# A change to a kernel

A Trainium2 kernel in raw Bass. Each change is traced through the code before it is run; then its result is given, and at the end why.

## The inputs

From the reference program:

~~~python
D_MODEL = 1024
BATCH = 1
SEQ = 128
DEPTH = 1
DEC_BATCH = 1
DEC_SEQ = 1024
PAST_LEN = 128
GRID_W = 64
FOURIER_GROUPS = 4
FOURIER_WIDTH = D_MODEL // 4
FOURIER_GROUP_DIM = FOURIER_WIDTH // FOURIER_GROUPS
POOL_WINDOWS = (2, 4, 8, 16)
POOL_WIDTH = D_MODEL // 4
POOL_GROUP_DIM = POOL_WIDTH // len(POOL_WINDOWS)
MLSTM_HEADS = 4
MLSTM_WIDTH = D_MODEL // 2
MLSTM_HEAD_DIM = MLSTM_WIDTH // MLSTM_HEADS
MLSTM_CHUNK = 64
N_DIR = 2
N_BRANCH = 3
N_GATE_COLS = N_DIR * 2 * MLSTM_HEADS
D_FF = -(-8 * D_MODEL // (3 * 256)) * 256
IN_WIDTHS = (FOURIER_WIDTH, POOL_WIDTH, MLSTM_WIDTH, MLSTM_WIDTH, MLSTM_WIDTH, MLSTM_WIDTH, N_GATE_COLS, N_BRANCH * D_MODEL)
IN_SPLITS = tuple(sum(IN_WIDTHS[:i + 1]) for i in range(len(IN_WIDTHS) - 1))
D_IN = sum(IN_WIDTHS)
RMS_EPS = 1e-6
POS_BASE = 10000.0
kernel_name = 'hybrid_fourier_pool_mlstm_flow_step'
_drawn_inputs = setup_inputs
def setup_inputs(seed: int = 0) -> dict:
    key = jax.random.key(seed)
    ks = jax.random.split(key, 20)
    H, DH = MLSTM_HEADS, MLSTM_HEAD_DIM
    nrm = jax.random.normal
    gate_base = jnp.stack([jnp.zeros((H,), jnp.float32), jnp.linspace(3.0, 6.0, H, dtype=jnp.float32)])
    return {
        'x_prompt': nrm(ks[0], (BATCH, SEQ, D_MODEL), jnp.float32),
        'x_sample': nrm(ks[1], (DEC_BATCH, DEC_SEQ, D_MODEL), jnp.float32),
        'state_C': 0.3 * nrm(ks[2], (DEC_BATCH, DEPTH, N_DIR, H, DH, DH), jnp.float32),
        'state_n': 0.3 * nrm(ks[3], (DEC_BATCH, DEPTH, N_DIR, H, DH), jnp.float32),
        'state_m': nrm(ks[4], (DEC_BATCH, DEPTH, N_DIR, H), jnp.float32),
        'c': nrm(ks[5], (DEC_BATCH, D_MODEL), jnp.float32),
        'c_ctx': nrm(ks[6], (D_MODEL,), jnp.float32),
        'w_ada': 0.5 * D_MODEL ** -0.5 * nrm(ks[7], (DEPTH, D_MODEL, 6 * D_MODEL), jnp.float32),
        'b_ada': 0.02 * nrm(ks[8], (DEPTH, 6 * D_MODEL), jnp.float32),
        'norm_g': 1.0 + 0.05 * nrm(ks[9], (DEPTH, 4, D_MODEL), jnp.float32),
        'w_in': D_MODEL ** -0.5 * nrm(ks[10], (DEPTH, D_MODEL, D_IN), jnp.float32),
        'b_gate': gate_base[None, None] + 0.1 * nrm(ks[11], (DEPTH, N_DIR, 2, H), jnp.float32),
        'w_proj_f': FOURIER_WIDTH ** -0.5 * nrm(ks[12], (DEPTH, FOURIER_WIDTH, D_MODEL), jnp.float32),
        'w_pool': POOL_GROUP_DIM ** -0.5 * nrm(ks[13], (DEPTH, len(POOL_WINDOWS), POOL_GROUP_DIM, POOL_GROUP_DIM), jnp.float32),
        'pool_scale': 1.0 + 0.1 * nrm(ks[14], (DEPTH, POOL_WIDTH), jnp.float32),
        'w_proj_p': POOL_WIDTH ** -0.5 * nrm(ks[15], (DEPTH, POOL_WIDTH, D_MODEL), jnp.float32),
        'w_proj_m': MLSTM_WIDTH ** -0.5 * nrm(ks[16], (DEPTH, MLSTM_WIDTH, D_MODEL), jnp.float32),
        'w_out': D_MODEL ** -0.5 * nrm(ks[17], (DEPTH, D_MODEL, D_MODEL), jnp.float32),
        'w_ffn_in': D_MODEL ** -0.5 * nrm(ks[18], (DEPTH, D_MODEL, 2 * D_FF), jnp.float32),
        'w_ffn_out': D_FF ** -0.5 * nrm(ks[19], (DEPTH, D_FF, D_MODEL), jnp.float32),
    }
def setup_inputs(seed=0):
    import zlib
    import numpy as np
    out = dict(_drawn_inputs(seed))
    spreads = {}
    factors = {'pool_scale': 4.319, 'state_C': 2.851, 'state_m': 2.821}
    for name, (base, spread) in spreads.items():
        noise = np.random.default_rng([zlib.crc32(name.encode()), seed]).standard_normal(out[name].shape)
        drawn = base * np.exp(spread * noise) if base else spread * noise
        out[name] = __import__('jax').numpy.asarray(drawn.astype(out[name].dtype))
    for name, factor in factors.items():
        out[name] = (out[name] * factor).astype(out[name].dtype)
    return out
~~~

## The kernel

This version passes the check below. Parts that the changes do not touch are left out, as marked.

~~~python
from contextlib import ExitStack
import concourse.bass as bass
import numpy as np
from concourse import mybir
F32 = mybir.dt.float32
F32R = mybir.dt.float32r
ACT = mybir.ActivationFunctionType
ALU = mybir.AluOpType
AX = mybir.AxisListType
P = 128
D = 1024
KT = D // P
LAT, CTX = 1024, 128
T = LAT + CTX
NT = T // P
GW = 384
NG = T // GW
# ... lines 18 to 23 left out
DFF = 2816
FT = DFF // P
# ... lines 26 to 41 left out
ZA_UNITS = 4
# ... lines 43 to 46 left out
U_ZB = U_F + F_UNITS
U_E = U_ZB + Z2_UNITS - ZA_UNITS
# ... lines 49 to 53 left out
Z_COUNT = Z1_UNITS + 1 + Z2_UNITS
# ... lines 55 to 63 left out
E_UNITS = 2 * KT
FO_K = (8, 7, 7)
MG, MX = 3, 2
KH = KT // 2
PAIRS, LATE = FT, 3
U_FF = U_E + NG * E_UNITS
U_FO = U_FF + 2 * PAIRS + 2 * LATE
U_END = U_FO + NG * FT
W_OUT = Z_COUNT + KT
W_FI = Z_COUNT + E_UNITS
W_FO = W_FI + 2 * FT
FO_TAIL = FT - 3
# ... lines 76 to 85 stand in the diff
_at = 0
for _name, _w in (("pos_r", 4 * 16), ("pos_c", 4 * 64), ("sum2", 2), ("rev", P), ("tri_f", P), ("tri_b", P), ("last", P), ("first", P), ("mask_f", P),
                  ("mask_b", P), ("pool", 8 * P), ("cb", 2 * P)):
    CB[_name] = slice(_at, _at + _w)
# ... lines 90 to 143 left out
def build(nc, x_prompt, x_sample, state_C, state_n, state_m, vectors, w_ada, w_stream, b_gate, w_pool,
          k_base, k_cst, k_dft, y_prompt, y_sample, new_C, new_n, new_m):
    z_dram = nc.dram_tensor("z_scratch", (Z1_UNITS + Z2_UNITS, P, T), F32).ap()
    mix_dram = nc.dram_tensor("mix_scratch", (KT, P, T), F32).ap()
# ... lines 148 to 153 left out
    with ExitStack() as top:
        def sb(stack, name, shape, dt=F32):
            return stack.enter_context(nc.sbuf_tensor(name, shape, dt))
# ... lines 157 to 161 left out
        def sem(name):
            return top.enter_context(nc.semaphore(name))
        ps = top.enter_context(nc.psum_tensor("bank", [P, 8, 512], F32))
        bank = [ps[:, i] for i in range(8)]
# ... lines 166 to 175 left out
        stat = sb(top, "stat", [P, NT, 6])
# ... lines 177 to 227 left out
        bg = sb(s2, "bg", [P, NGC])
        sm = sb(s2, "sm", [P, 2, H])
# ... lines 230 to 237 stand in the diff
        rows_m = sb(s2, "rows_m", [NJ, 2, P])
        g_rows = sb(s2, "g_rows", [2 * NJ, P])
        s2p = ExitStack()
        m_st = sb(s2p, "m_st", [P, 2, GW])
        pT = sb(s2p, "pT", [P, 2, GW])
        s2p.close()
        s2m = ExitStack()
# ... lines 245 to 276 left out
        s3b.close()
        S_hi1 = sb(s3, "S_hi1", [P, 4, 512], F32R)
        S_raw1, S_lo1 = raw_and_low(s3, "S1", [P, 4, 512])
        s1b = sb(s3, "s1b", [P, 2, GW])
        v1 = sb(s3, "v1", [P, GW])
        v2 = sb(s3, "v2", [P, GW])
# ... lines 283 to 289 stand in the diff
        S_hi, S_lo, S_raw = (S_hi0, S_hi1), (S_lo0, S_lo1), (S_raw0, S_raw1)
        s3t = ExitStack()
        B_hi, B_lo, B_raw = {}, {}, {}
        B_hi["B11"] = sb(s3t, "B11_hi", [P, KH, GW], F32R)
        B_lo["B11"] = sb(s3t, "B11_lo", [P, KH, GW], F32R)
        B_hi["B21"] = sb(s3t, "B21_hi", [P, KH, GW], F32R)
# ... lines 296 to 306 stand in the diff
        f_hi = sb(s3o, "f_hi", [P, FR, GW], F32R)
        f_raw, f_lo = raw_and_low(s3o, "f", [P, FR, GW])
# ... lines 309 to 315 stand in the diff
        mx_in = sb(s3m, "mx_in", [P, MX, GW])
        mx_hi = sb(s3m, "mx_hi", [P, KT, GW], F32R)
        mx_lo = sb(s3m, "mx_lo", [P, KT, GW], F32R)
        s3m.close()
        B_hi["T4"] = sb(s3, "T4_hi", [P, KH, GW], F32R)
# ... lines 321 to 324 left out
        s_whi, s_wlo, s_unit = sem("w_hi_ready"), sem("w_lo_ready"), sem("unit_multiplied")
# ... lines 326 to 338 left out
        s_zst = [sem(f"z_stored{i}") for i in range(2)]
# ... lines 340 to 355 left out
        s_qk, s_int, s_iev, s_t, s_e, s_p, s_wv, s_intra, s_kvm, s_num, s_den, s_hd, s_cup = (
# ... lines 357 to 360 left out
        s_hst = [sem(f"h_stored{i}") for i in range(2)]
        s_hl = [sem(f"h_and_o_landed{i}") for i in range(2)]
        s_hs, s_ht, s_ho = sem("h_summed"), sem("h_transposed"), sem("h_gated")
        s_host = [sem(f"hm_stored{i}") for i in range(2)]
        s_new = sem("new_state_stored")
        s_mx = [sem(f"mx_landed{i}") for i in range(MX)]
        s_mxh, s_mxl = sem("mx_high"), sem("mx_low")
        s_mg = [sem(f"merge_landed{i}") for i in range(MG)]
        s_ym, s_ya, s_yh, s_yl = (sem(n) for n in ("branches_gated", "y_summed", "y_high", "y_low"))
        s_g1 = sem("gain1_landed")
        s_pl, s_xp = sem("pos_landed"), sem("pos_added")
        s_yt, s_ystat, s_yscale, s_x1, s_xstat, s_xrc, s_xh, s_xtt, s_h2r = (
# ... lines 373 to 381 left out
        s_fh, s_flo = sem("f_high"), sem("f_low")
# ... lines 383 to 388 stand in the diff
        def residue(g):
            return 2 - g
        def position(m):
            return 3 * (m // 3) + CHAIN[m % 3]
        def tile_at(q):
            return residue(q // 3) + 3 * (q % 3)
        def kind_of(q):
            return int(tile_at(q) == NT - 1)
# ... lines 397 to 408 left out
        def unit_done(eng, n):
            if not isinstance(n, int) or n < U_FF:
                eng.wait_ge(s_unit, n + 1)
            elif n >= U_FO:
                eng.wait_ge(s_unit, n - (U_FO - U_FF) + 1)
            elif (n - U_FF) // 2 < LATE:
                eng.wait_ge(s_prod, product_done((n - U_FF) // 2, 4))
            else:
                eng.wait_ge(s_pc, 2 * plain_index((n - U_FF) // 2 % PAIRS) + 2)
# ... lines 418 to 460 left out
        def _(sp):
# ... lines 462 to 532 left out
            for n in range(U_E, U_END):
# ... lines 534 to 546 left out
                else:
# ... lines 548 to 551 left out
                    if n >= U_FO + 2:
                        f_load(n - U_FO - 2)
                    if u == 10:
                        for q in range(3 * ((n - U_FO) // FT), 3 * ((n - U_FO) // FT) + 3):
# ... lines 556 to 561 stand in the diff
                pe.wait_ge(s_wlo, split_index(n) + 1)
# ... lines 563 to 567 left out
            def ada_unit(n, n0, part, b, before):
# ... lines 569 to 576 left out
                m.then_inc(s_unit, 1)
# ... lines 578 to 725 left out
            flat, half = "p d c h -> p (d c h)", "p c h -> p (c h)"
# ... lines 727 to 834 left out
            def e1(g):
                for c in range(KT):
                    n = U_E + g * E_UNITS + c
                    b0 = 3 - 3 * (c % 2)
                    unit_ready(n)
                    if c >= 2:
                        pe.wait_ge(s_ym, KT * g + c - 1)
                    elif g:
                        pe.wait_ge(s_yscale, 2 * (3 * g - 2 + c - 1) + 2)
                    elif c:
                        pe.wait_ge(s_zev, 3 * Z_COUNT)
                    else:
                        pe.wait_ge(s_ho, NT)
                        pe.wait_ge(s_num, 2 * NT)
                        pe.wait_ge(s_cup, 2 * NT)
                    for b, ks in enumerate(((0, 1), (2, 3), (4, 5, 6, 7))):
                        for k in ks:
                            if c == 0:
                                pe.wait_ge(s_mxl, KT * g + k + 1)
                            wh, wl = W(n % SPL, k)
# ... lines 855 to 861 stand in the diff
                if m:
                    pe.wait_ge(s_h2r, m)
                pe.wait_ge(s_xh, m + 1)
                for k in range(KT):
                    t = pe.transpose(bank[6 + k // KH][:, ktile(k % KH)], tb[:, m % 3, ktile(k)], ident)
                t.then_inc(s_xtt, 1)
            def e2(g):
                def piece(k, t):
                    n = U_E + g * E_UNITS + KT + k
                    for half in range(2):
                        r = slice(512 * half, 512 * half + 512)
# ... lines 873 to 890 stand in the diff
                            unit_ready(U_E + g * E_UNITS + KT + k)
                            pe.wait_ge(s_yl, KT * g + k + 1)
                        m = piece(k, t)
                        if t == CHAIN[-1] and k < KT - 1:
                            m.then_inc(s_unit, 1)
                    m.then_inc(s_unit if t == CHAIN[-1] else s_yt, 1)
            def product(j, i):
                a, b = pair_units(j)
                par, x = j % 2, PRODUCTS.index(i)
                out = product_bank(j, i)
                if i == 4:
# ... lines 902 to 912 stand in the diff
                        pe.wait_ge(s_bl, 6)
                    elif i != 2:
                        pe.wait_ge(s_tl, {6: 3, 5: 2, 7: 4, 3: 1, 4: 5}[i])
                if i == 1:
                    unit_ready(a)
# ... lines 918 to 964 left out
            def fo(g):
                def piece(u, t):
                    n, v, q = U_FO + FT * g + u, FT * g + u, 3 * g + t
                    for half in range(2):
                        r = slice(512 * half, 512 * half + 512)
                        m = mm3(pe, bank[2 * (q % 4) + half][:, :], f_hi[:, v % FR, ktile(t)], f_lo[:, v % FR, ktile(t)],
                                w_hi[:, n % SPL, r], w_lo[:, n % SPL, r], u == 0, u == FT - 1)
                    return m
# ... lines 973 to 1005 left out
        def _(act):
# ... lines 1007 to 1099 left out
            def mixers():
# ... lines 1101 to 1120 left out
                for what in GATE_PHASE:
# ... lines 1122 to 1131 left out
                    elif what == "G1":
                        act.wait_ge(s_gd, GD_ABS)
                        act.activation(lse[:].rearrange(flat), absf[:].rearrange(flat), ACT.Exp, scale=-1.0).then_inc(s_ga, 1)
                        act.wait_ge(s_ga, 1)
                        act.activation(lse[:].rearrange(flat), lse[:].rearrange(flat), ACT.Ln, bias=1.0).then_inc(s_ga, 1)
# ... lines 1137 to 1144 left out
                for part in range(2 * NG):
                    zi = ZI_H + part // NG
# ... lines 1147 to 1152 stand in the diff
                x = i * 2 + d
                c = chunk(i, d)
# ... lines 1155 to 1158 left out
                act.copy(sdec_now[:, d], grow(sdec, d, c)).then_inc(s_sn, 1)
# ... lines 1160 to 1166 left out
                                       ACT.Copy, scale=sdec_now[:, d, h:h + 1])
                m.then_inc(s_iev, 1)
# ... lines 1169 to 1188 stand in the diff
                    act.wait_ge(s_unit, U_E + E_UNITS * (x // KT))
                act.copy(yy_hi[:, x % KT], ya[:, x % 2]).then_inc(s_yh, 1)
            def root(m, col, out):
                return act.activation(stat[:, m, out:out + 1], stat[:, m, col:col + 1], ACT.Sqrt, bias=eps[:, 0:1],
                                      scale=(0.25 if col == 0 else 1.0) / D)
            def y_square(m):
# ... lines 1195 to 1201 left out
                act.activation(tb[:, m % 3].rearrange("p (b n) -> p b n", b=2), ps[:, b:b + 2, :], ACT.Square,
                               accum_out=stat[:, m, 0:1]).then_inc(s_ystat, 1)
                act.wait_ge(s_ystat, 2 * (m) + 1)
                root(m, 0, 1).then_inc(s_ystat, 1)
            def x_square(m):
                act.wait_ge(s_x1, m + 1)
                act.activation(tb[:, m % 3], xt[:, m % 3], ACT.Square, accum_out=stat[:, m, 2:3]).then_inc(s_xstat, 1)
                act.wait_ge(s_xstat, 2 * (m) + 1)
                root(m, 2, 3).then_inc(s_xstat, 1)
            def x_norm(m):
                act.wait_ge(s_xrc, m + 1)
                act.activation(tb[:, m % 3], xt[:, m % 3], ACT.Copy, scale=stat[:, m, 3:4]).then_inc(s_xh, 1)
            def h2_out(m):
                g, t = m // 3, CHAIN[m % 3]
                col = kind_of(position(m))
                act.wait_ge(s_xtt, m + 1)
                if m == 0:
# ... lines 1219 to 1224 stand in the diff
                        act.wait_ge(s_x1s[i], 16 * NG)
                for k in range(KT):
                    if g == 0:
                        out = hraw[:, k]
                    elif g == 1:
                        out = B_raw["T3" if k < KH else "B22"][:, k % KH, ktile(t)]
                    else:
                        out = c_raw[:, k, ktile(t)]
                    i = act.activation(out, bank[6 + k // KH][:, ktile(k % KH)], ACT.Identity,
                                       bias=mod[:, 3 * KT + k, col:col + 1], scale=A2[:, k, col:col + 1])
                i.then_inc(s_h2r, 1)
                if g == 0:
                    act.wait_ge(s_h2r, m + 1)
# ... lines 1238 to 1251 stand in the diff
                    split(n + AHEAD, n + AHEAD)
                    if g:
# ... lines 1254 to 1260 left out
                        elif c == 2:
                            x_norm(m + 1)
# ... lines 1263 to 1278 stand in the diff
                    if k == E2_TAIL + 1:
                        y_square(3 * g)
# ... lines 1281 to 1288 left out
            def t_high(i):
                name = ("B22", "T1", "T2", "T3", "T4")[i]
                if i == 0:
                    act.wait_ge(s_h2r, 6)
                    act.wait_ge(s_unit, U_E + E_UNITS * (NG - 1) + KT)
                else:
                    act.wait_ge(s_tw, (0, 2, 3, 4, 6)[i])
                if name == "T4":
                    act.wait_ge(s_yl, NG * KT)
                act.copy(B_hi[name][:], B_raw[name][:]).then_inc(s_th, 1)
# ... lines 1299 to 1306 stand in the diff
                        act.wait_ge(s_prod, product_done(j - 2, 3))
                    act.copy(S_hi[j % 2][:, i], S_raw[j % 2][:, i]).then_inc(s_Sh, 1)
# ... lines 1309 to 1314 left out
            def fi():
                for j in range(PAIRS):
                    par = j % 2
# ... lines 1318 to 1320 left out
                    if j >= 2:
                        act.wait_ge(s_pv, vector_step(j - 2, "f1"))
                    act.copy(s1b[:, par], product_bank(j, 1)[:, 0:GW]).then_inc(s_pact, 1)
# ... lines 1324 to 1339 left out
                    act.activation(s1b[:, par], s1b[:, par], ACT.Silu).then_inc(s_pact, 1)
# ... lines 1341 to 1348 left out
                    act.wait_ge(s_pv, vector_step(j, "c12"))
# ... lines 1350 to 1354 left out
                        third_silu(j)
                for j in range(LATE):
# ... lines 1357 to 1364 stand in the diff
                if v >= FR:
                    unit_done(act, U_FO + v - FR)
                act.copy(f_hi[:, v % FR], f_raw[:, v % FR]).then_inc(s_fh, 1)
            def o_square(q):
                if q % 3 == 2:
# ... lines 1370 to 1379 stand in the diff
            def fo(g):
                for u in range(FT):
                    v = FT * g + u
# ... lines 1383 to 1386 left out
                        o_square(3 * g + 1)
                    if v == 0:
# ... lines 1389 to 1396 stand in the diff
            start()
            project()
# ... lines 1399 to 1406 left out
        def _(dve):
# ... lines 1408 to 1412 left out
            def x_evac(c):
                for half in range(2):
                    dve.wait_ge(s_xt, 2 * c + half + 1)
                    ps = bank[2 * (c % 2) + half][:, :].rearrange("p (k r w) -> p k r w", k=4, r=2)
# ... lines 1417 to 1469 left out
            def gates(step):
                flat, half = "p d c h -> p (d c h)", "p c h -> p (c h)"
# ... lines 1472 to 1536 left out
            def mixers():
# ... lines 1538 to 1552 left out
                half = LAT // 2
# ... lines 1554 to 1640 left out
            def h_gate(n):
                dve.wait_ge(s_ht, n + 1)
                o = o_sb[:, n % 2].rearrange("p h t -> p (h t)")
                dve.tensor_tensor(o, o, bank[3][:, :], ALU.mult).then_inc(s_ho, 1)
            def mlstm():
# ... lines 1646 to 1651 left out
                for part in range(2 * NG):
# ... lines 1653 to 1659 left out
                    for k in MX_PARTS[part]:
# ... lines 1661 to 1667 stand in the diff
                dve.tensor_tensor(yy_lo[:, x % KT], ya[:, x % 2], yy_hi[:, x % KT].bitcast(F32),
                                  ALU.subtract).then_inc(s_yl, 1)
            def y_scale(m):
                b, q = Y_BANK[CHAIN[m % 3]], position(m)
                dve.wait_ge(s_ystat, 2 * (m) + 2)
                dve.reciprocal(stat[:, m, 1:2], stat[:, m, 1:2]).then_inc(s_yscale, 1)
                dve.wait_ge(s_yscale, 2 * (m) + 1)
                dve.wait_ge(s_g1, 32)
                gains = G1cx if kind_of(q) else G1bc
                dve.scalar_tensor_tensor(tb[:, m % 3].rearrange("p (b n) -> p b n", b=2), ps[:, b:b + 2, :],
                                         stat[:, m, 1:2], gains[:].rearrange("p (b n) -> p b n", b=2), ALU.mult,
                                         ALU.mult).then_inc(s_yscale, 1)
            def x_add(m):
                dve.wait_ge(s_yscale, 2 * (m) + 2)
                dve.wait_ge(s_xl[m % 3], 16 * (NT + m // 3 + 1))
                dve.wait_ge(s_xp, pos_adds(m))
                dve.tensor_tensor(xt[:, m % 3], xt[:, m % 3], tb[:, m % 3], ALU.add).then_inc(s_x1, 1)
# ... lines 1685 to 1693 left out
            def e1(g):
                for c in range(KT):
                    x = KT * g + c
                    n = U_E + g * E_UNITS + c
                    b0 = 3 - 3 * (c % 2)
# ... lines 1699 to 1710 left out
                    elif g and c == 3:
# ... lines 1712 to 1722 stand in the diff
                    b_low(2)
            def t_step(i):
# ... lines 1725 to 1727 left out
                B11l, B21l = (B_lo[n][:].bitcast(F32) for n in ("B11", "B21"))
# ... lines 1729 to 1734 stand in the diff
                dve.tensor_tensor(out, a, b, op).then_inc(s_tw, 1)
# ... lines 1736 to 1769 left out
            def third_f(j):
# ... lines 1771 to 1775 left out
                dve.tensor_tensor(fp[:, :], sap[:, :], bank[7][:, 0:GW], ALU.mult).then_inc(s_fp, 1)
            def fi():
                for j in range(PAIRS):
                    par = j % 2
                    def add(name, out, a, i, *after):
                        dve.wait_ge(s_prod, product_done(j, i))
                        for step in after:
                            dve.wait_ge(s_pv, vector_step(j, step))
                        dve.tensor_tensor(out, a, product_bank(j, i)[:, 0:GW], ALU.add).then_inc(s_pv, 1)
# ... lines 1785 to 1788 left out
                    dve.wait_ge(s_pact, scalar_step(j, "s1"))
# ... lines 1790 to 1795 stand in the diff
                    split(ahead[1], ahead[1])
# ... lines 1797 to 1801 left out
                    add("c22", v2[:, :], v1[:, :], 7, "t")
# ... lines 1803 to 1810 stand in the diff
                    add("c12", v1[:, :], v1[:, :], 3)
# ... lines 1812 to 1819 left out
                    dve.wait_ge(s_pv, vector_step(j, "c21"))
# ... lines 1821 to 1823 left out
                    dve.tensor_tensor(c21[:, :], s1b[:, par], u2[:, :], ALU.mult).then_inc(s_pv, 1)
                    dve.wait_ge(s_pact, scalar_step(j, "sa2"))
                    dve.wait_ge(s_pv, vector_step(j, "c22"))
                    dve.tensor_tensor(v2[:, :], v1[:, :], v2[:, :], ALU.mult).then_inc(s_pv, 1)
                    if j >= LATE:
                        third_f(j)
                for j in range(LATE):
# ... lines 1831 to 1871 stand in the diff
            dve.wait_ge(s_vec, 1)
# ... lines 1873 to 1875 left out
            def x_norm(g):
                r = slice(g * GW, (g + 1) * GW)
                dve.wait_ge(s_xroot, g + 1)
                dve.reciprocal(rstd1[:, r], rstd1[:, r]).then_inc(s_xrstd, 1)
                dve.wait_ge(s_xrstd, g + 1)
                dve.tensor_tensor(xn[:, :, r], xT[:, :, r], b3(rstd1[:, r], KT), ALU.mult).then_inc(s_xn, 1)
            def start():
                for c in range(NT):
                    if c < NT - 1:
                        x_evac(c)
                    else:
                        for half in range(2):
                            dve.wait_ge(s_xt, 2 * c + half + 1)
# ... lines 1889 to 1917 left out
        def _(pool):
# ... lines 1919 to 2009 left out
            def hm_load(n):
# ... lines 2011 to 2015 left out
                if n >= 2:
                    pool.wait_ge(s_host[n % 2], 16 * (n // 2))
                pool.dma_start(o_sb[:, n % 2], z_dram[16:20, :, t].rearrange("a p t -> p a t")).then_inc(s_hl[n % 2], 16)
            def hm_store(n):
                c = HM_TILES[n]
# ... lines 2021 to 2031 stand in the diff
                    ml_load(i, d, False)
                if i == 2 or i >= 6:
                    for d in range(2):
                        pool.wait_ge(s_hst[d], 16 * i)
# ... lines 2036 to 2056 left out
            for d in range(2):
                pool.dma_start(new_C[0, 0, d].rearrange("h k v -> k h v"), st_ctx[:, d, :, 0:DH]).then_inc(s_new, 16)
# ... lines 2059 to 2066 left out
            for d in range(2):
                pool.dma_start(new_n[0, 0, d].rearrange("h k -> k h"), st_ctx[:, d, :, DH], allow_slow_non_contiguous=True).then_inc(s_new, 16)
            pool.dma_start(new_m[0], mnew[0:1, :, NT - 1]).then_inc(s_new, 16)
            for u in range(2):
                pool.wait_ge(s_host[u], 16 * (5 - u))
            pool.wait_ge(s_unit, U_E)
            for u in range(2):
                pool.wait_ge(s_zst[u], 8 * (Z_COUNT - 1))
# ... lines 2075 to 2093 stand in the diff
            def x_load(m):
                tok = tile_at(position(m)) * P
# ... lines 2096 to 2098 left out
                src = x_prompt[0] if kind_of(position(m)) else x_sample[0, tok:tok + P, :]
                pool.dma_start(xt[:, m % 3], src).then_inc(s_xl[m % 3], 16)
            def pos_load(m):
# ... lines 2102 to 2107 left out
                pool.dma_start(hraw[:].rearrange("p k n -> p (k n)"),
                               k_dft[F_UNITS + tile_at(position(m))]).then_inc(s_pl, 16)
            def pos_add(m):
# ... lines 2111 to 2114 left out
                pool.tensor_tensor(xt[:, m % 3], xt[:, m % 3], hraw[:].rearrange("p k n -> p (k n)"),
                                   ALU.add).then_inc(s_xp, 1)
            def e2(g):
                for m in range(3 * g, 3 * g + 3):
# ... lines 2119 to 2139 stand in the diff
                    pool.wait_ge(s_prod, product_done(j - 2, 3))
                out = S_raw[j % 2]
                A11, A12 = raw[:, a % RAW, 0:512], raw[:, a % RAW, 512:D]
                A21, A22 = raw[:, b % RAW, 0:512], raw[:, b % RAW, 512:D]
                pool.tensor_tensor(out[:, 0], A21, A22, ALU.add).then_inc(s_S, 1)
                pool.wait_ge(s_S, 4 * j + 1)
                pool.tensor_tensor(out[:, 1], out[:, 0], A11, ALU.subtract).then_inc(s_S, 1)
                pool.tensor_tensor(out[:, 2], A11, A21, ALU.subtract).then_inc(s_S, 1)
                pool.wait_ge(s_S, 4 * j + 2)
                pool.tensor_tensor(out[:, 3], A12, out[:, 1], ALU.subtract).then_inc(s_S, 1)
# ... lines 2150 to 2152 left out
            def fi():
# ... lines 2154 to 2166 left out
                for kind in range(2):
                    pool.dma_start(G2bc[:, kind], tab_dram[2 + kind:3 + kind].broadcast_to((P, D))).then_inc(s_g2, 16)
                for j in range(LATE):
# ... lines 2170 to 2180 stand in the diff
                e2(g)
# ... lines 2182 to 2188 stand in the diff
    u = np.ascontiguousarray(w.reshape(k // P, P, n // cols, cols).transpose(2, 1, 0, 3)).reshape(n // cols, P, k // P * cols)
    return u
# ... lines 2191 to 2226 left out
~~~

## The check

Each version is built for the chip and then run in the instruction-level simulator with its race detector on. The run must end, and the outputs must be finite and agree with the reference within bounds. A version can fail by a data race, a semaphore race, a deadlock, NaN or inf, wrong values, a read of memory that it has not written, or a refusal by the build. The simulator fills memory that was never written with NaN and refuses most reads of bytes that still belong to an earlier tile.

## Change 1, to the kernel above

~~~diff
--- before.py
+++ after.py
@@ -76,10 +76,11 @@
 E2_TAIL = KT - 3
 FR = 6
 CHAIN = (1, 0, 2)
+E2_HEAD = ((0, 1), (0, 0), (1, 1), (1, 0), (0, 2), (1, 2)) + tuple((k, t) for k in range(2, E2_TAIL) for t in CHAIN)
 Y_BANK = (0, 3, 6)
-PRODUCTS = (1, 6, 5, 7, 2, 3, 4)
+PRODUCTS = (1, 2, 6, 5, 7, 3, 4)
 RING = (2, 5, 3, 4, 0, 1)
-STEPS = ("u2", "t", "c22", "u3", "c11", "c12", "c21", "f1", "f2")
+STEPS = ("u2", "c11", "t", "c22", "u3", "c12", "c21", "f1", "f2")
 EVACUATED = {6: "u2", 5: "t", 7: "u3", 2: "c11", 3: "c12", 4: "c21"}
 V_C, V_CTX, V_BADA, V_NORM, V_PSC, V_ROWS = 0, 8, 16, 64, 96, 98
 CB = {}
@@ -230,8 +231,8 @@
         gts = sb(s2, "gts", [P, NT, NGC])
         def gate(name):
             return sb(s2, name, [P, 2, NT, H])
-        lf, absf, lse, cum, al, mtok, mprev, mnew, gneg, em, sdec, wst, carry, blast, mlast = (
-            gate(n) for n in ("lf", "absf", "lse", "cum", "al", "mtok", "mprev", "mnew", "gneg", "em", "sdec",
+        mnew, lf, absf, lse, cum, al, mtok, mprev, gneg, em, sdec, wst, carry, blast, mlast = (
+            gate(n) for n in ("mnew", "lf", "absf", "lse", "cum", "al", "mtok", "mprev", "gneg", "em", "sdec",
                               "wst", "carry", "blast", "mlast"))
         mrev = sb(s2, "mrev", [P, NJ])
         rows_a = sb(s2, "rows_a", [NJ, 2, P])
@@ -283,7 +284,8 @@
         u2 = sb(s3, "u2", [P, GW])
         c21 = sb(s3, "c21", [P, GW])
         s3a = ExitStack()
-        mg = sb(s3a, "mg", [P, MG, 3, GW])
+        G1cx = sb(s3a, "G1cx", [P, D])
+        mx_b = sb(s3a, "mx_b", [P, KT, GW])
         s3a.close()
         S_hi0 = sb(s3, "S_hi0", [P, 4, 512], F32R)
         S_raw0, S_lo0 = raw_and_low(s3, "S0", [P, 4, 512])
@@ -296,11 +298,14 @@
         B_lo["B21"] = sb(s3t, "B21_lo", [P, KH, GW], F32R)
         B_raw["T3"], B_lo["T3"] = raw_and_low(s3t, "T3", [P, KH, GW])
         B_raw["B22"], B_lo["B22"] = raw_and_low(s3t, "B22", [P, KH, GW])
+        s3g = ExitStack()
+        mg01 = sb(s3g, "mg01", [P, 2, 3, GW])
+        sb(s3g, "mg_pad", [P, 3, GW])
+        mg2 = sb(s3g, "mg2", [P, 3, GW])
+        s3g.close()
+        mg = (mg01[:, 0], mg01[:, 1], mg2[:])
         B_raw["T1"], B_lo["T1"] = raw_and_low(s3t, "T1", [P, KH, GW])
         B_raw["T2"], B_lo["T2"] = raw_and_low(s3t, "T2", [P, KH, GW])
-        s3g = ExitStack()
-        G1cx = sb(s3g, "G1cx", [P, D])
-        s3g.close()
         B_raw["T4"], B_lo["T4"] = raw_and_low(s3t, "T4", [P, KH, GW])
         s3t.close()
         s3o = ExitStack()
@@ -309,7 +314,8 @@
         x1t = sb(s3o, "x1t", [P, 3, D])
         ob = sb(s3o, "ob", [P, 2, D])
         G2bc = sb(s3o, "G2bc", [P, 2, D])
-        sb(s3o, "o_pad", [P, 2048])
+        o_sq = sb(s3o, "o_sq", [P, D])
+        sb(s3o, "o_pad", [P, D])
         s3.enter_context(s3o)
         s3m = ExitStack()
         ya = sb(s3m, "ya", [P, 2, GW])
@@ -383,6 +389,7 @@
         s_ot, s_ostat, s_oout = (sem(n) for n in ("o_tile_ready", "o_square_and_root", "o_rstd_scaled_and_added"))
         s_g2 = sem("gain2_landed")
         s_ost = [sem(f"out_stored{i}") for i in range(2)]
+        s_last = sem("last_out_stored")
         MX_PARTS = ((), (0, 1), (2, 3), (4, 5), (6,), (7,))
         def halves(g):
             return [(0, GW, 0)] if g < NG - 1 else [(0, LAT - g * GW, 0), (LAT - g * GW, GW, 1)]
@@ -556,6 +563,12 @@
                             x1_load(q)
             for v in range(NG * FT - 2, NG * FT):
                 f_load(v)
+            tok = tile_at(NT - 1) * P
+            for half in range(2):
+                r = slice(512 * half, 512 * half + 512)
+                sp.wait_ge(s_oout, 3 * (NT - 1) + 3 + half)
+                sp.dma_start(y_sample[0, tok:tok + P, r], ob[:, (NT - 1) % 2, r]).then_inc(s_last, 16)
+            sp.wait_ge(s_last, 32)
         @block.tensor
         def _(pe):
             def unit_ready(n):
@@ -855,7 +868,7 @@
                             m = mm3(pe, bank[b0 + b][:, 0:GW], wh, wl, mx_hi[:, k, :], mx_lo[:, k, :],
                                     k == ks[0], k == ks[-1])
                     m.then_inc(s_unit, 1)
-                    if g and c in (2, 4, 6):
+                    if g and c in (3, 5, 7):
                         x_turn(3 * (g - 1) + c // 2 - 1)
             def x_turn(m):
                 pe.wait_ge(s_yscale, 2 * (3 * (m // 3) + 3 - 1) + 2)
@@ -873,18 +886,19 @@
                         m = mm3(pe, bank[Y_BANK[t] + half][:, :], yy_hi[:, k, ktile(t)], yy_lo[:, k, ktile(t)],
                                 w_hi[:, n % SPL, r], w_lo[:, n % SPL, r], k == 0, k == KT - 1)
                     return m
-                for k in range(E2_TAIL):
-                    unit_ready(U_E + g * E_UNITS + KT + k)
-                    pe.wait_ge(s_yl, KT * g + k + 1)
-                    for t in (1, 2, 0):
-                        if k == 0 and t == 1:
-                            pe.wait_ge(s_ym, KT * g + KT - 1)
-                        elif k == 0 and t == 2 and g:
-                            pe.wait_ge(s_h2r, 3 * g)
-                        elif k == 0 and t == 0:
-                            pe.wait_ge(s_ym, KT * g + KT)
-                        m = piece(k, t)
-                    m.then_inc(s_unit, 1)
+                for k, t in E2_HEAD:
+                    if t == 1:
+                        unit_ready(U_E + g * E_UNITS + KT + k)
+                        pe.wait_ge(s_yl, KT * g + k + 1)
+                    if k == 0 and t == 1:
+                        pe.wait_ge(s_ym, KT * g + KT - 1)
+                    elif k == 0 and t == 2 and g:
+                        pe.wait_ge(s_h2r, 3 * g)
+                    elif k == 0 and t == 0:
+                        pe.wait_ge(s_ym, KT * g + KT)
+                    m = piece(k, t)
+                    if t == 2:
+                        m.then_inc(s_unit, 1)
                 for t in CHAIN:
                     for k in range(E2_TAIL, KT):
                         if t == CHAIN[0]:
@@ -902,11 +916,11 @@
                     pe.wait_ge(s_pact, scalar_step(j, "s1"))
                 elif j:
                     pe.wait_ge(s_pv, vector_step(j - 1, EVACUATED[PRODUCTS[x + 1]]))
-                elif i == 1:
+                elif x == 0:
                     pe.wait_ge(s_ym, NG * KT)
-                elif i == 5:
+                elif x == 2:
                     pe.wait_ge(s_yscale, 2 * (3 * NG - 3) + 2)
-                elif i == 2:
+                elif x == 4:
                     pe.wait_ge(s_yscale, 2 * (3 * NG - 2) + 2)
                 if j == 0:
                     if i == 1:
@@ -1147,6 +1161,13 @@
                     if part % NG == 0:
                         split(zi + SHIFT_B + AHEAD, zi + SHIFT_B + AHEAD)
                     merge_evac(zi, part % NG)
+                    if part == 2:
+                        act.wait_ge(s_cup, 2 * NT)
+                        for d in range(2):
+                            act.wait_ge(s_hst[d], 16 * NT)
+                            act.wait_ge(s_zst[d], 8 * (Z_COUNT - 5))
+                        mg_load(0)
+                        mg_load(1)
                     for k in MX_PARTS[part]:
                         mx_piece(0, k)
             def ml_step(i, d, zi, zi0):
@@ -1169,20 +1190,22 @@
                 merge_evac(zi, 1)
                 merge_evac(zi, 2)
             def mx_piece(g, k):
-                x = KT * g + k
-                act.wait_ge(s_mx[x % MX], 16 * (x // MX + 1))
-                if x == 0:
+                if g == 0:
+                    act.wait_ge(s_mx[k % MX], 16 * (k // MX + 1))
+                else:
+                    act.wait_ge(s_mx[k // KH], 16 * (KT // MX + g))
+                if g == 0 and k == 0:
                     act.wait_ge(s_kvm, 2 * NT)
                 if g and k == 0:
                     act.wait_ge(s_unit, U_E + E_UNITS * (g - 1) + KT)
-                act.copy(mx_hi[:, k], mx_in[:, x % MX]).then_inc(s_mxh, 1)
+                act.copy(mx_hi[:, k], mx_b[:, k] if g else mx_in[:, k % MX]).then_inc(s_mxh, 1)
             merge = z_dram[Z1_UNITS + 4:Z1_UNITS + Z2_UNITS].rearrange("(b c) p t -> c p b t", b=3)
             def mg_load(x):
                 g, c = divmod(x, KT)
                 if x >= MG:
                     act.wait_ge(s_ya, 2 * (x - MG + 1))
                 r = residue(g) * GW
-                act.dma_start(mg[:, x % MG], merge[c, :, :, r:r + GW]).then_inc(s_mg[x % MG], 16)
+                act.dma_start(mg[x % MG], merge[c, :, :, r:r + GW]).then_inc(s_mg[x % MG], 16)
             def y_high(x):
                 act.wait_ge(s_ya, 2 * (x + 1))
                 if x >= KT and x % KT == 0:
@@ -1219,6 +1242,8 @@
                     act.wait_ge(s_xp, pos_adds(2))
                 elif g == 0:
                     act.wait_ge(s_bl, 2 * m)
+                elif m == 3:
+                    act.wait_ge(s_new, 80)
                 elif m == 6:
                     act.wait_ge(s_xh, NT)
                     for i in range(3):
@@ -1238,14 +1263,6 @@
                     for name, ks in (("B11", slice(0, KH)), ("B21", slice(KH, KT))):
                         act.copy(B_hi[name][:, :, ktile(t)], hraw[:, ks]).then_inc(s_bh, 1)
             def e1(g):
-                if g == 0:
-                    act.wait_ge(s_unit, U_E)
-                    for u in range(2):
-                        act.wait_ge(s_zst[u], 8 * (Z_COUNT - 1))
-                    act.wait_ge(s_host[0], 16 * 5)
-                    act.wait_ge(s_host[1], 16 * 4)
-                    mg_load(0)
-                    mg_load(1)
                 for c in range(KT):
                     x = KT * g + c
                     n = U_E + g * E_UNITS + c
@@ -1263,16 +1280,21 @@
                             x_square(m + 2)
                         elif c == 3:
                             x_norm(m + 2)
+                        elif c == 4:
                             h2_out(m)
-                        elif c == 5:
+                        elif c == 6:
                             h2_out(m + 1)
-                        elif c == 7:
-                            h2_out(m + 2)
                     if c:
                         y_high(x - 1)
+                    if x == 0:
+                        for u in range(2):
+                            act.wait_ge(s_zst[u], 8 * (Z_COUNT - 1))
+                            act.wait_ge(s_host[u], 16 * (5 - u))
                     if x + 2 < NG * KT:
                         mg_load(x + 2)
                 y_high(KT * g + KT - 1)
+                if g:
+                    h2_out(3 * g - 1)
             def e2(g):
                 for k in range(KT):
                     n = U_E + g * E_UNITS + KT + k
@@ -1299,8 +1321,6 @@
             def s_high(j):
                 for i in range(4):
                     act.wait_ge(s_S, 4 * j + i + 1)
-                    if i == 0 and j == 0:
-                        act.wait_ge(s_ya, 2 * NG * KT)
                     if i == 0 and j == 1:
                         unit_done(act, U_FF - 1)
                     if i == 0 and j >= 2:
@@ -1357,8 +1377,8 @@
                     for n in pair_units(PAIRS + j + 1):
                         split(n, n)
                     if j == LATE - 1:
-                        f_high(0)
-                        f_high(1)
+                        for v in range(3):
+                            f_high(v)
                     third_silu(j)
             def f_high(v):
                 act.wait_ge(s_fl[v % FR], 16 * (v // FR + 2))
@@ -1370,10 +1390,8 @@
                     unit_done(act, U_FO + FT * (q // 3 + 1) - 1)
                 else:
                     act.wait_ge(s_ot, 2 * (q // 3) + q % 3 + 1)
-                if q >= 2:
-                    act.wait_ge(s_ost[q % 2], 16 * (q // 2))
                 b = 2 * (q % 4)
-                act.activation(ob[:, q % 2].rearrange("p (b n) -> p b n", b=2), ps[:, b:b + 2, :], ACT.Square,
+                act.activation(o_sq[:].rearrange("p (b n) -> p b n", b=2), ps[:, b:b + 2, :], ACT.Square,
                                accum_out=stat[:, q, 4:5]).then_inc(s_ostat, 1)
                 act.wait_ge(s_ostat, 2 * (q) + 1)
                 root(q, 4, 5).then_inc(s_ostat, 1)
@@ -1389,8 +1407,8 @@
                         split(U_FO + 2, U_FO + 2)
                     if U_FO + v + AHEAD < U_END:
                         split(U_FO + v + AHEAD, U_FO + v + AHEAD)
-                    if v + 2 < NG * FT:
-                        f_high(v + 2)
+                    if v + 3 < NG * FT:
+                        f_high(v + 3)
                 if g == NG - 1:
                     o_square(NT - 1)
             silu_vectors()
@@ -1661,7 +1679,7 @@
                         mx_piece(0, k)
             def mx_piece(g, k):
                 dve.wait_ge(s_mxh, KT * g + k + 1)
-                dve.tensor_tensor(mx_lo[:, k], mx_in[:, (KT * g + k) % MX], mx_hi[:, k].bitcast(F32),
+                dve.tensor_tensor(mx_lo[:, k], mx_b[:, k] if g else mx_in[:, k % MX], mx_hi[:, k].bitcast(F32),
                                   ALU.subtract).then_inc(s_mxl, 1)
             def y_low(x):
                 dve.wait_ge(s_yh, x + 1)
@@ -1712,11 +1730,11 @@
                         x_rstd(m + 2)
                     dve.wait_ge(s_unit, n + 1)
                     dve.wait_ge(s_mg[x % MG], 16 * (x // MG + 1))
-                    dve.scalar_tensor_tensor(mg[:, x % MG], mg[:, x % MG], 1.0, ps[:, b0:b0 + 3, 0:GW], ALU.add,
+                    dve.scalar_tensor_tensor(mg[x % MG], mg[x % MG], 1.0, ps[:, b0:b0 + 3, 0:GW], ALU.add,
                                              ALU.mult).then_inc(s_ym, 1)
                     if c:
                         y_low(x - 1)
-                    if g == 1 and c in (4, 6):
+                    if g == 1 and c in (5, 7):
                         b_low(c // 2 - 2)
                 y_low(KT * g + KT - 1)
                 if g == 1:
@@ -1729,6 +1747,7 @@
                 B12, B22, T1, T2, T4 = (B_raw[n][:] for n in ("T3", "B22", "T1", "T2", "T4"))
                 if i == 0:
                     dve.wait_ge(s_h2r, 6)
+                    dve.wait_ge(s_ya, 2 * NG * KT)
                 out, a, b, op = ((T1, B12, B11, ALU.subtract), (T1, T1, B11l, ALU.subtract),
                                  (T2, B22, T1, ALU.subtract), (B12, B22, B12, ALU.subtract),
                                  (T4, B21, T2, ALU.subtract), (T4, T4, B21l, ALU.add))[i]
@@ -1790,6 +1809,7 @@
                     if j:
                         dve.wait_ge(s_pv, vector_step(j - 1, "f2"))
                     add("u2", u2[:, :], s1b[:, par], 6)
+                    add("c11", s1b[:, par], s1b[:, par], 2)
                     if j:
                         split(ahead[0], ahead[0])
                     add("t", v1[:, :], u2[:, :], 5, "u2")
@@ -1803,8 +1823,6 @@
                     add("u3", u2[:, :], u2[:, :], 7)
                     if j == 0:
                         x_add(8)
-                    add("c11", s1b[:, par], s1b[:, par], 2)
-                    if j == 0:
                         x_rstd(7)
                     if j + 1 < PAIRS:
                         s_low(j + 1)
@@ -1831,41 +1849,53 @@
                     for n in pair_units(PAIRS + j + 1):
                         split(n, n)
                     if j == LATE - 1:
-                        f_low_part(0)
-                        f_low_part(1)
+                        for v in range(3):
+                            f_low_part(v)
                     third_f(j)
             def f_low_part(v):
                 dve.wait_ge(s_fh, v + 1)
                 dve.tensor_tensor(f_lo[:, v % FR], f_raw[:, v % FR], f_hi[:, v % FR].bitcast(F32),
                                   ALU.subtract).then_inc(s_flo, 1)
-            def o_out(q):
+            def o_gain(q):
                 b = 2 * (q % 4)
-                dve.wait_ge(s_ostat, 2 * (q) + 2)
-                dve.reciprocal(stat[:, q, 5:6], stat[:, q, 5:6]).then_inc(s_oout, 1)
-                dve.wait_ge(s_oout, 3 * (q) + 1)
+                if q % 3 == 2:
+                    unit_done(dve, U_FO + FT * (q // 3 + 1) - 1)
+                else:
+                    dve.wait_ge(s_ot, 2 * (q // 3) + q % 3 + 1)
                 if q == 0:
                     dve.wait_ge(s_g2, 32)
-                dve.scalar_tensor_tensor(ob[:, q % 2].rearrange("p (b n) -> p b n", b=2), ps[:, b:b + 2, :],
-                                         stat[:, q, 5:6], G2bc[:, kind_of(q)].rearrange("p (b n) -> p b n", b=2),
-                                         ALU.mult, ALU.mult).then_inc(s_oout, 1)
-                dve.wait_ge(s_oout, 3 * (q) + 2)
+                if q >= 2:
+                    dve.wait_ge(s_ost[q % 2], 16 * (q // 2))
+                dve.tensor_tensor(ob[:, q % 2].rearrange("p (b n) -> p b n", b=2), ps[:, b:b + 2, :],
+                                  G2bc[:, kind_of(q)].rearrange("p (b n) -> p b n", b=2),
+                                  ALU.mult).then_inc(s_oout, 1)
+            def o_out(q):
+                dve.wait_ge(s_ostat, 2 * q + 2)
+                dve.reciprocal(stat[:, q, 5:6], stat[:, q, 5:6]).then_inc(s_oout, 1)
+                dve.wait_ge(s_oout, 3 * q + 2)
                 dve.wait_ge(s_x1l[q % 3], 16 * (q // 3 + 2))
-                dve.tensor_tensor(ob[:, q % 2], ob[:, q % 2], x1t[:, q % 3], ALU.add).then_inc(s_oout, 1)
+                for r in ((slice(0, D),) if q < NT - 1 else (slice(0, 512), slice(512, D))):
+                    dve.scalar_tensor_tensor(ob[:, q % 2, r], ob[:, q % 2, r], stat[:, q, 5:6], x1t[:, q % 3, r],
+                                             ALU.mult, ALU.add).then_inc(s_oout, 1)
             def fo(g):
                 for u in range(FT):
                     v = FT * g + u
                     if g and u == 0:
+                        o_gain(3 * g - 1)
+                    if g and u == 1:
                         o_out(3 * g - 1)
                     if u == FO_TAIL + 1:
-                        o_out(3 * g)
-                        o_out(3 * g + 1)
+                        for q in (3 * g, 3 * g + 1):
+                            o_gain(q)
+                            o_out(q)
                     if v == 0:
                         split(U_FO + 2, U_FO + 2)
                     if U_FO + v + AHEAD < U_END:
                         split(U_FO + v + AHEAD, U_FO + v + AHEAD)
-                    if v + 2 < NG * FT:
-                        f_low_part(v + 2)
+                    if v + 3 < NG * FT:
+                        f_low_part(v + 3)
                 if g == NG - 1:
+                    o_gain(NT - 1)
                     o_out(NT - 1)
             dve.memset(eps[:], EPS).then_inc(s_set, 1)
             dve.memset(c_pad[:], 0.0).then_inc(s_cz, 1)
@@ -2021,11 +2051,15 @@
                 pool.wait_ge(s_ho, n + 1)
                 at = c % 3 * GW + c // 3 * P
                 pool.dma_start(mix_dram[4:8, :, at:at + P].rearrange("a p t -> p a t"), o_sb[:, n % 2]).then_inc(s_host[n % 2], 16)
-            def mx_load(x):
-                g, k = divmod(x, KT)
-                if x >= MX:
-                    pool.wait_ge(s_mxl, x - MX + 1)
-                pool.dma_start(mx_in[:, x % MX], mix_dram[k, :, residue(g) * GW:(residue(g) + 1) * GW]).then_inc(s_mx[x % MX], 16)
+            def mx_load(k):
+                if k >= MX:
+                    pool.wait_ge(s_mxl, k - MX + 1)
+                pool.dma_start(mx_in[:, k % MX], mix_dram[k, :, residue(0) * GW:(residue(0) + 1) * GW]).then_inc(s_mx[k % MX], 16)
+            def mx_load_half(g, i):
+                pool.wait_ge(s_mxl, KT * g)
+                pool.dma_start(mx_b[:, KH * i:KH * (i + 1)],
+                               mix_dram[KH * i:KH * (i + 1), :, residue(g) * GW:(residue(g) + 1) * GW].rearrange(
+                                   "a p t -> p a t")).then_inc(s_mx[i], 16)
             for i in range(1, NT):
                 for d in range(2):
                     ml_store(i - 1, d)
@@ -2075,19 +2109,23 @@
             pool.wait_ge(s_tabs, 16)
             pool.dma_start(G1bc[:], tab_dram[0:1].broadcast_to((P, D))).then_inc(s_g1, 16)
             pool.dma_start(G1cx[:], tab_dram[1:2].broadcast_to((P, D))).then_inc(s_g1, 16)
-            pool.wait_ge(s_new, 80)
             def x1_store(m):
                 pool.wait_ge(s_x1, m + 1)
                 pool.dma_start(x1_dram[position(m)], xt[:, m % 3]).then_inc(s_x1s[m % 3], 16)
             def e1(g):
+                if g < NG - 1:
+                    for i in range(2):
+                        mx_load_half(g + 1, i)
+                if g == 1:
+                    pool.wait_ge(s_new, 80)
                 for c in range(KT):
                     x = KT * g + c
                     pool.wait_ge(s_ym, x + 1)
                     if x >= 2:
                         pool.wait_ge(s_yl, x - 1)
-                    pool.tensor_tensor(ya[:, x % 2], mg[:, x % MG, 0], mg[:, x % MG, 1], ALU.add).then_inc(s_ya, 1)
+                    pool.tensor_tensor(ya[:, x % 2], mg[x % MG][:, 0], mg[x % MG][:, 1], ALU.add).then_inc(s_ya, 1)
                     pool.wait_ge(s_ya, 2 * x + 1)
-                    pool.tensor_tensor(ya[:, x % 2], ya[:, x % 2], mg[:, x % MG, 2], ALU.add).then_inc(s_ya, 1)
+                    pool.tensor_tensor(ya[:, x % 2], ya[:, x % 2], mg[x % MG][:, 2], ALU.add).then_inc(s_ya, 1)
                     if g and c == 2:
                         for m in range(3 * (g - 1), 3 * g):
                             x1_store(m)
@@ -2119,21 +2157,20 @@
                     x_load(m)
                 pos_load(3 * g)
                 for k in range(KT):
-                    if g < NG - 1:
-                        mx_load(KT * (g + 1) + k)
                     if k in (2, 4, 6):
                         m = 3 * g + k // 2 - 1
                         pos_add(m)
                         if k < 6:
                             pos_load(m + 1)
-                if g == NG - 1:
-                    combine(0)
+                    if g == NG - 1 and k == 2:
+                        combine(0)
             def combine(j):
                 a, b = pair_units(j)
                 for n in (a, b):
                     pool.wait_ge(s_raw[n % RAW], slot_count(n, n))
                 if j == 0:
-                    pool.wait_ge(s_ya, 2 * NG * KT)
+                    pool.wait_ge(s_mxl, NG * KT)
+                    pool.wait_ge(s_yscale, 6)
                 elif j == 1:
                     unit_done(pool, U_FF - 1)
                 else:
@@ -2170,11 +2207,11 @@
                     f_store(2, j, fp[:, :], s_fp, plain_index(j) + 1)
             def out_store(q):
                 tok = tile_at(q) * P
-                pool.wait_ge(s_oout, 3 * (q) + 3)
+                pool.wait_ge(s_oout, 3 * q + 3)
                 dst = y_prompt[0] if kind_of(q) else y_sample[0, tok:tok + P, :]
                 pool.dma_start(dst, ob[:, q % 2]).then_inc(s_ost[q % 2], 16)
             def fo(g):
-                for q in range(3 * g, 3 * g + 3):
+                for q in range(3 * g, min(3 * g + 3, NT - 1)):
                     out_store(q)
             for g in range(NG):
                 e1(g)
@@ -2182,7 +2219,7 @@
             fi()
             for g in range(NG):
                 fo(g)
-            pool.wait_ge(s_ost[0], 16 * 5)
+            pool.wait_ge(s_ost[0], 16 * 4)
             pool.wait_ge(s_ost[1], 16 * 4)
 def _tiles(w, cols=P):
     k, n = w.shape
~~~

### Trace

1. Hunks in order.
- `E2_HEAD`; `PRODUCTS` puts 2 second; `STEPS` puts `c11` second.
- `mnew` becomes the first gate buffer.
- `s3a` holds `G1cx` and `mx_b` under S0. `mg` becomes `mg01`, `mg_pad`, `mg2`, under T1/T2/T4.
- `o_sq` is taken out of `o_pad`; `s_last` is added; SP stores the last tile in halves.
- PE: `x_turn` at c = 3, 5, 7; e2 head order; first-pair bank waits keyed by x.
- ACT: early `mg_load(0/1)`; `mx_piece` from `mx_b`; `h2_out` moves; the `s_ya` wait leaves `s_high`; `f_high` runs three ahead; `o_square` writes `o_sq`.
- DVE: the same partners; `c11` moves; `o_out` is split into `o_gain` and `o_out`.
- Pool: `mx_load_half`, a later `s_new` wait, `combine(0)` at k == 2, the last store dropped.

2. Space. Does the overlay still fit? `s3t` has B11 and B21 high and low, 4 x 6144 = 24576. T3, B22, T1, T2, T4 add 5 x 6144 = 30720 if each raw/low pair shares bytes, giving 55296. `s3o` gives 9216 + 9216 + 12288 + 8192 + 8192 + 4096 + 4096 = 55296. `mg` is 9216 + 4608 + 4608 = 18432, which is T1 + T2 + T4. `s3a` is 4096 + 12288 = 16384, which is S_hi0 plus S_raw0. Nothing grows.

3. Can S0 be written over a live `G1cx` or `mx_b`? `combine(0)` waits `s_mxl, NG * KT` = 24, the last `mx_b` read, and `s_yscale, 6`. The context tile has residue 2 and q = 2, so g = 0; `CHAIN[2]` = 2 makes it m = 2, whose scale increments to 2*2+2 = 6. `s_high(0)` follows through `s_S`. The removed `s_ya` wait guarded `mg`, which has left these bytes.

4. `mg` against T1: `t_step(0)` waits `s_ya, 2 * NG * KT` = 48, after the last pool read, and later steps follow on DVE. With MG = 3, `mg_load(3)` waits `s_ya` >= 2, so slot 0 has been read.

5. Early `mg_load(0/1)`: c = 0 reads units Z1+4, +12, +20 and c = 1 reads +5, +13, +21. If Z2 has 4 + 24 units, leaving four stores outstanding keeps units 24 to 27 out, so +21 is covered. `8 * (Z_COUNT - 5)` is 8 below the full count per missing unit. Which s2 buffers lie below `mg01`, the reason for `s_cup` and `s_hst`, is in left-out lines, as is what `mnew` lies over. Not guessed.

6. `s_mx` counts: MX = 2, so eight first loads give 64 per semaphore. `16 * (KT // MX + g)` gives 80 for g = 1 and 96 for g = 2. `mx_load_half(2)` waits `s_mxl` 16, so every read of the previous contents is over; each semaphore has one load in flight.

7. PE head: order (0,1), (0,0), (1,1), (1,0), (0,2), (1,2). Units 0 and 1 increment `s_unit` at t == 2, in order, after their last use. Could (0,2) wait for ever on `s_h2r, 3 * g`? ACT calls `h2_out(3g-1)` after `y_high` of c = 7, before e2. It needs `x_turn` from PE c = 7 and, for m = 2, `s_bl` 4, given by DVE's `b_low(1)` at c = 7. `b_low(1)` needs `h2_out(1)` at ACT c = 6, which needs `s_bl` 2 from DVE c = 5. No cycle.

8. Products. Seven on six banks: x = 0..6 uses 2, 5, 3, 4, 0, 1, 2. For j = 0, x == 2 opens bank 3 after y_scale(6), whose tile t = 1 had banks 3 and 4; x == 4 opens bank 0 after y_scale(7), with banks 0 and 1. Later pairs wait for `EVACUATED[PRODUCTS[x + 1]]`, the previous user of the bank. DVE issues u2, c11, t, c22, u3, c12, matching `STEPS`. In-place `c11` reads and writes `s1b` behind u2's read on the same engine, with no wait on u2 between.

9. `f_high(v + 3)`: FR = 6, and the slot waits for unit v - 3, finished by then. `f_load(v + 3)` follows the raw load of unit v + 5; RAW is left out, so only a small RAW could stall it.

10. Output counts: `o_gain` raises `s_oout` to 3q+1, the reciprocal to 3q+2, the final add to 3q+3. For q = 8 the two halves give 27 and 28; SP waits 27 and 28. `ob` slot 0 is stored by Pool for q = 0, 2, 4, 6, so 16*4 is right. `ob` reuse waits `s_ost`, now in `o_gain`.

11. PSUM around `o_square`. Before, DVE first read `ps[:, b:b + 2, :]` after `dve.wait_ge(s_ostat, 2 * (q) + 2)`, so ACT's Square had finished. Now is DVE's first read still behind that? `o_gain` waits only `s_ot` (or `unit_done`), `s_g2` and `s_ost`, then does `dve.tensor_tensor(ob..., ps[:, b:b + 2, :], G2bc...)`. `o_square` waits on the same `s_ot` or `unit_done` and reads the same `ps[:, b:b + 2, :]`. For q = 0: b = 0, both start at `s_ot` >= 1, both read banks 0 and 1 on all 128 partitions. For q = 4, b = 0 again, same picture; for q = 8, both are released by the same last `s_unit`. The `s_ostat` wait sits in `o_out`, after the read.

12. Is a read beside a read harmless? The Trainium skill's PSUM page says not: any two of TensorE, ScalarE and VectorE in one bank and quadrant at once raise `PSUM_COLLISION`, a ScalarE read with a VectorE read included, and the readers mostly get wrong data. No wait separates them in either direction. `s_ost` concerns the store two tiles back, `s_g2` the gain load. The two are released together and each streams 1024 elements, so an overlap is very likely.

13. PE's next write into the bank: with the counts kept, 3q+2 still follows both reads, since the reciprocal waits for `s_ostat`. The exact PE wait is left out.

14. Weighing: steps 3 to 10 close on printed waits, apart from the overlays and RAW that are left out and the overwrite by `c11` in step 8. The main open place is ACT's Square and DVE's `o_gain` reading the same two banks unordered, met first at q = 0. It counts as a PSUM bank conflict if the detector judges reads against reads, as the chip does; values alone would agree in a simulator that ignores it. The forecast is a bank conflict there, with real doubt whether the check flags two reads.

Verdict before the run: it fails with a data race (chance of passing: 42 in 100).

### Result

The version failed with a data race.

~~~text
PsumBankConflict: PSUM bank conflict (core 0): DVE READ(bank) and the earlier Activation READ(bank) both use PSUM bank 0, partitions 0-31, and nothing orders them: the earlier instruction is Activation instruction #950 and engine DVE is only synchronized with Activation instructions through #949.
Prior Instruction I-13090 : ACT Activation wait:S[o_tile_ready]>=1 out=[dt.float32@o_sq_set:[[1024, 128], [1, 1024]], dt.float32@stat_set+4:[[54, 128], [1, 1]]] in=[dt.float32@bank_set:[[4096, 128], [1, 1024]], 0, 1, 0] func=ActivationFunctionType.Square  update:S[o_square_and_root]++1
Current Instruction I-15913 : DVE TensorTensor wait:S[gain2_landed]>=32 out=[dt.float32@ob_set:[[2048, 128], [1, 1024]]] in=[dt.float32@bank_set:[[4096, 128], [1, 1024]], dt.float32@G2bc_set:[[2048, 128], [1, 1024]]] op=AluOpType.mult  update:S[o_rstd_scaled_and_added]++1
~~~

## Trying a fix

Step 11 found it: Activation #950 is `o_square(0)`, released by `o_tile_ready` >= 1; DVE I-15913 is `o_gain(0)`, waiting for `gain2_landed` >= 32. The repair must put `o_gain` behind the Square for every q: `s_ostat` >= 2q + 1, leaving the root free alongside.

~~~diff
--- before.py
+++ after.py
@@ -1859,8 +1859,5 @@
             def o_gain(q):
                 b = 2 * (q % 4)
-                if q % 3 == 2:
-                    unit_done(dve, U_FO + FT * (q // 3 + 1) - 1)
-                else:
-                    dve.wait_ge(s_ot, 2 * (q // 3) + q % 3 + 1)
+                dve.wait_ge(s_ostat, 2 * q + 1)
                 if q == 0:
                     dve.wait_ge(s_g2, 32)
~~~

The Square raises `s_ostat` to 2q + 1 and itself waited for PE, so the new wait orders DVE behind both. The root's increment follows the counted one. DVE met `s_ostat` at the same places before the change, so a cycle is unlikely. `s_oout` keeps its counts, and 3q + 2 still follows both bank reads. PE's bank reuse wait and the rest of the run, hidden so far, are the remaining doubt. Chance of passing: 88 in 100.

The patched version passed the check.

The run confirms that the one wait orders the two reads, and that the hunks kept run to the end; no hunk was tested alone, and the patched version was not run on a chip. It cures the fault, giving up only the overlap of `o_gain` with the Square, not with the root. "The repair must put `o_gain` behind the Square" is too strong: `o_square` waiting for `s_oout` >= 3q + 1 would order them too, though that was not run and part of where ACT calls `o_square` is left out.

## Why change 1 failed

The rule is the one in the message and on the Trainium skill's PSUM page: two engines on one bank and quadrant need an order, reads beside reads included. Before the change `dve.wait_ge(s_ostat, 2 * (q) + 2)` stood ahead of DVE's only read of the tile; splitting `o_out` left it behind that read. On a chip the reads would likely overlap, with `PSUM_COLLISION` and wrong data; this kernel was not run there.

The trace in hindsight. Steps 11 and 12 decided it. Step 8 is right for x = 0 to 5 but incomplete: product x of pair j follows x + 1 of pair j - 1 on its bank, while x = 6 follows x = 0 of the same pair, covered by the printed `scalar_step(j, "s1")` wait that the step leaves out. The patched version keeps the hunks of steps 3 to 9, so the doubts over overlays, `RAW` and the early `mg_load` are settled for the check, as is PE's bank reuse in step 13. Steps 5, 9 and 13 leaned on left-out lines. The doubt in step 14, whether two reads are flagged, is settled by the message.

To carry over. When a change moves an engine's PSUM access ahead of its wait on another engine's access to the same bank and quadrant, check that some other wait still orders the two, even if both only read; different output buffers do not help.
